# A change to a kernel

A Trainium2 kernel in Tile. Each change is traced through the code before it is run; then its result is given, and at the end why.

## The inputs

From the reference program:

~~~python
D_MODEL = 1024
BATCH = 1
SEQ = 256
DEPTH = 2
N_HEADS = 8
N_KV_HEADS = 2
HEAD_DIM = 64
ATTN_WIDTH = N_HEADS * HEAD_DIM
KV_WIDTH = N_KV_HEADS * HEAD_DIM
WINDOW = 128
ROT_DIM = HEAD_DIM // 4
ROPE_THETA = 500000.0
HGRN_HEADS = 4
HGRN_HEAD_DIM = 128
HGRN_WIDTH = HGRN_HEADS * HGRN_HEAD_DIM
CHUNK = 64
NORM_EPS = 1e-6
MASK_VALUE = -1e30
SPLITS = (ATTN_WIDTH, KV_WIDTH, KV_WIDTH, ATTN_WIDTH,
          HGRN_WIDTH, HGRN_WIDTH, HGRN_WIDTH, HGRN_WIDTH,
          D_MODEL, D_MODEL)
IN_WIDTH = 2 * ATTN_WIDTH + 2 * KV_WIDTH + 4 * HGRN_WIDTH + 2 * D_MODEL
DEPTH_2 = 1
N_ATT_HEADS = 8
ATT_WIDTH = N_ATT_HEADS * HEAD_DIM
Q_BLOCK = 128
CONV_WIDTH = 512
CONV_K = 3
N_GROUPS = 4
EXPERTS_PER_GROUP = 4
N_EXPERTS = N_GROUPS * EXPERTS_PER_GROUP
TOP_K_IN_GROUP = 2
D_EXPERT = 256
PLE_DIM = 256
EPS = 1e-6
NEG_INF = -1e30
PROJ_SIZES = (ATT_WIDTH, ATT_WIDTH, ATT_WIDTH, N_ATT_HEADS,
              CONV_WIDTH, CONV_WIDTH, CONV_WIDTH, D_MODEL, D_MODEL)
def setup_inputs(seed=0):
    out = dict(first_inputs(seed))
    for name, value in second_inputs(seed + 1).items():
        if name != "x":
            out[name + "_2"] = value
    return out
def setup_inputs(seed=0):
    import zlib
    import numpy as np
    out = dict(_drawn_inputs(seed))
    spreads = {}
    factors = {'attn_sinks': 8.0,
     'lb_logits': 6.515,
     'q_norm_g_2': 3.968,
     'k_norm_g_2': 4.785,
     'b_rg_2': 3.176,
     'b_re_2': 21.435,
     'ple_norm_g_2': 6.364}
    for name, (base, spread) in spreads.items():
        noise = np.random.default_rng([zlib.crc32(name.encode()), seed]).standard_normal(out[name].shape)
        drawn = base * np.exp(spread * noise) if base else spread * noise
        out[name] = __import__('jax').numpy.asarray(drawn.astype(out[name].dtype))
    for name, factor in factors.items():
        out[name] = (out[name] * factor).astype(out[name].dtype)
    return out
~~~

## The kernel

This version passes the check below. Parts that the changes do not touch are left out, as marked.

~~~python
from contextlib import ExitStack, contextmanager
from collections import deque
import numpy as np
import concourse.bass as bass
import concourse.tile as tile
from concourse import mybir
F32 = mybir.dt.float32
F32R = mybir.dt.float32r
I32 = mybir.dt.int32
AF = mybir.ActivationFunctionType
OP = mybir.AluOpType
AX = mybir.AxisListType
PSUM = bass.MemoryType.PSUM
SEQ = 256
DM = 1024
KT = DM // 128
EPS = 1e-6
NEG = -1e30
LEVELS = (1, 2, 4, 8, 16, 32)
# ... lines 20 to 25 stand in the diff
    a, b = i[:, None], i[None, :]
    cols, at = [], {}
    def put(name, arr):
        arr = np.asarray(arr, np.float32).reshape(128, -1)
        at[name] = (sum(c.shape[1] for c in cols), arr.shape[1])
        cols.append(arr)
    put("ident", a == b)
    put("ustrict", a < b)
    put("uincl", a <= b)
    put("zeros", np.zeros((128, 128)))
# ... lines 36 to 43 stand in the diff
    n_keep = sum(c.shape[1] for c in cols)
    put("masks", np.stack([(a // (2 * w) == b // (2 * w)) & (a % (2 * w) < w) & (b % (2 * w) >= w)
                           for w in LEVELS], 1))
    return np.concatenate(cols, 1), at, n_keep
class Weights:
    def __init__(self):
        self.parts, self.units, self.off = [], [], 0
    def add(self, tag, arr):
        arr = np.ascontiguousarray(arr).reshape(128, -1)
        self.units.append((tag, self.off, arr.shape[1]))
        self.parts.append(arr.reshape(-1))
        self.off += arr.size
    def rows(self, tag, m):
        k, n = m.shape
        per = min(2048 // n, k // 128)
        m = m.reshape(k // (128 * per), per, 128, n).transpose(0, 2, 1, 3)
        for u in m:
            self.add(tag, u)
# ... lines 62 to 67 left out
def lay_out(w_in, w_up_attn, w_up_hgrn, w_out, w_in_2, w_out_att_2, w_out_conv_2, w_o_2,
            w_gate_2, w_up_2, w_down_2, w_pg_2, w_ple_2):
    ws = Weights()
    for l in range(2):
# ... lines 72 to 80 left out
        ws.cols("uph", w_up_hgrn[l])
        ws.cols("ga", w[:, 3328:4352])
        ws.cols("upa", w_up_attn[l].reshape(2, 4, 64, DM).transpose(1, 0, 2, 3).reshape(512, DM))
        for c in range(2):
            ws.rows("out", w_out[l][:, c * 512:(c + 1) * 512])
    w = w_in_2[0]
    ws.rows("q", w[:, 0:512])
    ws.rows("k", w[:, 512:1024])
    for c in range(2):
        ws.add("v", w[:, 1024 + 260 * c:1284 + 260 * c].reshape(KT, 128, 260).transpose(1, 0, 2))
    ws.cols("cc", w[:, 2056:2568])
    ws.cols("cu", w[:, 2568:3080])
    ws.cols("cb", w[:, 1544:2056])
    ws.cols("gb", w[:, 4104:5128])
    ws.cols("uph", w_out_conv_2[0])
    ws.cols("ga", w[:, 3080:4104])
    ws.cols("upa", w_out_att_2[0])
# ... lines 98 to 108 stand in the diff
class Ctx:
    pass
@contextmanager
def ahead(g, n):
    tc = g.tc
    tc.cur_priority -= n
    g.off += n
    yield
    g.off -= n
    tc.cur_priority += n
def build(tc, h, units, at, n_keep, out):
    nc = tc.nc
    es = ExitStack()
    with es:
        g = Ctx()
        g.nc, g.tc, g.h, g.at = nc, tc, h, at
        g.off = 0
        g.wp = es.enter_context(tc.tile_pool(name="weights", bufs=1))
        g.keep = es.enter_context(tc.tile_pool(name="keep", bufs=1))
        g.acc = es.enter_context(tc.tile_pool(name="acc", bufs=4, space=PSUM))
        g.sm = es.enter_context(tc.tile_pool(name="sm", bufs=4, space=PSUM))
        g.units = units
# ... lines 131 to 133 left out
        with tc.tile_pool(name="first", bufs=1) as pool:
            g.p = pool
            last = second_mix(g, *first_block(g))
        with tc.tile_pool(name="moe", bufs=1, reuse_waits="tile") as pool:
            g.p = pool
            ple_out(g, out, moe(g, last))
def bcast(ap, n=128):
    return bass.AP(tensor=ap.tensor, offset=ap.offset, ap=[[0, n]] + [list(x) for x in ap.ap])
class Stream:
    RAW = 3
    def __init__(self, g):
        self.g = g
        self.loaded = self.split = self.taken = 0
        self.raw, self.half = {}, {}
        self.n = 2 * len(g.units)
        self.done = set()
        self.low = 0
# ... lines 151 to 163 stand in the diff
            else:
                for c in range(2):
                    s = slice(c * w // 2, (c + 1) * w // 2)
                    g.nc.sync.dma_start(out=t[:, s], in_=src[:, s])
            self.raw[self.loaded] = t
            self.loaded += 1
    def prepare(self, upto):
        g = self.g
        while self.split < min(upto, self.limit, self.low + self.bufs):
            i = self.split
            u, s = divmod(i, 2)
            self.load(u + self.RAW)
            w = g.units[u][2] // 2
            raw = self.raw[u][:, s * w:(s + 1) * w]
            hi = t4(g, "whi", F32R, (128, 1040))
            lo = t4(g, "wlo", F32R, (128, 1040))
            with ahead(g, -10), ExitStack() as es:
                for ins in self.behind:
                    es.enter_context(g.tc.issue_after(ins))
                a = g.nc.scalar.copy(hi[:, :w], raw)
                b = g.nc.vector.tensor_sub(lo[:, :w], raw, hi[:, :w].bitcast(F32))
            self.last = a, b
            self.half[i] = (hi, lo, w)
            if s:
                del self.raw[u]
            self.split += 1
    def pump(self):
        if self.split < self.low + self.bufs - self.slack:
            self.prepare(self.split + 1)
    def take(self, tag, n):
        i = self.taken
        assert self.g.units[i // 2][0] == tag, (tag, self.g.units[i // 2])
        self.taken += 1
        self.prepare(i + 1)
        hi, lo, w = self.half[i]
        v = lambda t: t[:, :w].rearrange("p (k c) -> p k c", c=n)
        return i, v(hi), v(lo)
    def free(self, i):
        self.done.add(i)
        del self.half[i]
        while self.low in self.done:
            self.low += 1
# ... lines 206 to 214 left out
    def __init__(self, hi, lo, have=()):
        self.hi, self.lo, self.have = hi, lo, set(have)
class Filler:
# ... lines 218 to 237 left out
    def until(self, gen):
        while gen in self.q:
            before = len(self.q)
# ... lines 241 to 244 left out
def mm3(g, out, wl, wr, first, last):
    nc = g.nc
    (ah, al), (bh, bl) = wl, wr
    nc.tensor.matmul(out, ah, bh, start=first, stop=False)
    nc.tensor.matmul(out, ah, bl, start=False, stop=False)
    nc.tensor.matmul(out, al, bh, start=False, stop=last)
def rows_job(g, specs, act, n, nk=KT, per=None, tile_first=False):
    hT, lT = act.hi, act.lo
    per = per or max(1, min(1024 // n, nk // 2))
    nh = nk // per
    def part(t, ps, j, hi, lo):
        s = slice(t * 128, (t + 1) * 128)
        for k in range(per):
            kk = j * per + k
            mm3(g, ps[:, :n], (hT[:, kk, s], lT[:, kk, s]), (hi[:, k], lo[:, k]), kk == 0, kk == nk - 1)
    if tile_first:
        held = {}
        for t in range(2):
            for tag, evac in specs:
                ps = g.acc.tile([128, 512], F32, tag="acc", name="acc")
# ... lines 265 to 277 left out
    else:
        for tag, evac in specs:
            while len(act.have) < 2:
                yield WAIT
            ps = [g.acc.tile([128, 512], F32, tag="acc", name="acc") for _ in range(2)]
            for jj in range(0, nh, 2):
                held = {}
# ... lines 285 to 296 left out
def cols_job(g, tag, act, ncol, evac, nk=KT):
# ... lines 298 to 301 left out
    hT, lT = act.hi, act.lo
    for c in range(ncol // 128):
        if c % 2 == 0:
            ps = g.acc.tile([128, 2, 256], F32, tag="acc", name="acc")
# ... lines 306 to 320 left out
def start(g, n_keep):
    nc, h = g.nc, g.h
    g.st = Stream(g)
# ... lines 324 to 329 left out
    def c(name, n=0):
        o, k = g.at[name]
        return g.const[:, o:o + (n or k)]
    g.c = c
    g.half = g.keep.tile([128, 8], F32, name="half")
# ... lines 335 to 339 left out
    ps = g.sm.tile([128, 512], F32, tag="s", name="warm")
    for i in range(n):
        g.nc.tensor.matmul(ps[:, 0:256], g.zero[:, 0:128], g.zero, start=True, stop=True)
def rsqrt_mean(g, out, ss, n, scale=1.0, eps=EPS):
# ... lines 344 to 346 left out
class MeanRoot:
    def __init__(self, g, x, scr, scale=1.0):
        self.g, self.x, self.scr, self.scale = g, x, scr, scale
        self.ss = g.p.tile([128, 2], F32, tag="ss", name="ss", bufs=2)
# ... lines 351 to 354 left out
        g, ss = self.g, self.ss
        r = g.p.tile([128, 1], F32, tag="rs", name="rs", bufs=2)
# ... lines 357 to 359 left out
def norm_scale(g, x, wb, h, r, behind=None):
# ... lines 361 to 369 left out
    ss = g.p.tile([128, 2], F32, tag="ss2", name="ss2")
# ... lines 371 to 378 left out
    for _ in range(2):
# ... lines 380 to 387 left out
def split_to(g, hi, lo, src):
    return g.nc.scalar.copy(hi, src), g.nc.vector.tensor_sub(lo, src, hi.bitcast(F32))
# ... lines 390 to 393 left out
        ps = g.sm.tile([128, 4, 128], F32, tag="s", name="tr")
        for k in range(4):
            nc.tensor.transpose(ps[:, k], src[:, (b + k) * 128:(b + k + 1) * 128], g.c("ident"))
        last = split_to(g, dst.hi[:, b:b + 4, s], dst.lo[:, b:b + 4, s], ps)
# ... lines 398 to 419 left out
        last = rest(0, False)
# ... lines 421 to 429 left out
        last = rest(t, True)
    return last
def load_row(g, tag, src, n=DM):
    t = g.p.tile([128, n], F32, tag=tag, name=tag, bufs=g.nwb if tag == "wb" else 1)
# ... lines 434 to 447 left out
    pos = k.tile([128, 2], I32, name="pos")
    nc.sync.dma_start(out=pos, in_=h["positions"][0].rearrange("(t p) -> p t", p=128))
    freq = k.tile([128, 8], F32, name="freq")
    half = np.arange(8, dtype=np.float32)
# ... lines 452 to 475 left out
    return g.p.tile(list(shape), dt, tag="t2", name=name, bufs=g.nt2)
def t4(g, name, dt=F32, shape=(128, 4, 256)):
    return g.mid.tile(list(shape), dt, tag="t4", name=name, bufs=g.nt4)
# ... lines 479 to 483 left out
def t8(g, name, dt=F32, shape=(128, 8, 256)):
    return g.mid.tile(list(shape), dt, tag="t8", name=name, bufs=4)
def silu2(g, out, x, scr):
    g.nc.scalar.activation(scr, x, AF.Tanh, scale=0.5)
# ... lines 488 to 491 left out
    wb = load_row(g, "wb", h["norm_w"][0])
    nc.sync.dma_start(out=g.x[1], in_=h["x"][0, 128:256, :])
    last = None
    for l in range(2):
        last = first_layer(g, l, wb, last)
        wb = load_row(g, "wb", h["norm_w"][1] if l == 0 else h["final_norm_w"])
# ... lines 498 to 514 left out
    both = Pair(g, "lb")
    ps = g.sm.tile([128, 4, 128], F32, tag="s", name="lbp")
    for a in range(4):
        nc.tensor.matmul(ps[:, a], g.c("ident")[0:4, a:a + 1].to_broadcast([4, 128]), g.lbr, start=True, stop=True)
    ps = ps.rearrange("p a d -> p (a d)")
# ... lines 520 to 524 left out
    hT = Act(t8(g, "hTh", F32R), t8(g, "hTl", F32R))
# ... lines 526 to 586 left out
    g.st.bufs, g.st.slack = 6, 1
    bT.hi, bT.lo = t4(g, "bTh", F32R), t4(g, "bTl", F32R)
# ... lines 589 to 592 left out
    aT = attention(g, l, qk, va, zT, jz)
    g.st.bufs, g.st.slack = 8, 0
# ... lines 595 to 602 left out
        g.nc.vector.scalar_tensor_tensor(s, s, 1.0, ps, op0=OP.add, op1=OP.mult)
# ... lines 604 to 609 left out
        nc.vector.scalar_tensor_tensor(s, s, 1.0, ps, op0=OP.add, op1=OP.mult)
        nc.vector.tensor_add(m, m, s)
        hi, lo = (x[:, 2 * c:2 * c + 2] for x in (g.mT.hi, g.mT.lo))
        nc.scalar.activation(hi, m, AF.Copy, scale=0.5)
        nc.vector.scalar_tensor_tensor(lo, m, 0.5, hi.bitcast(F32), op0=OP.mult, op1=OP.subtract)
# ... lines 615 to 618 left out
    hT, lT = g.mT.hi, g.mT.lo
    for c, ts in order:
        ps = {t: g.acc.tile([128, 512], F32, tag="acc", name="acc") for t in ts}
# ... lines 622 to 638 left out
    held = {}
    g.st.bufs, g.st.slack = 9, 0
    g.fl.all()
    if mixed:
        first, last = [(0, (0, 1)), (1, (0,))], [(1, (1,))]
    else:
        first, last = [(0, (0,)), (1, (0,))], [(0, (1,)), (1, (1,))]
# ... lines 646 to 653 left out
    for src, dst, name in ((f, F, "fTp"), (kin, K, "kTp")):
# ... lines 655 to 657 left out
                nc.tensor.transpose(ps[:, a], src[t][:, a * 128:(a + 1) * 128], g.c("ident"))
# ... lines 659 to 662 left out
        ts = slice(t * 128, (t + 1) * 128)
        ps = g.sm.tile([128, 4, 128], F32, tag="s", name="sc")
        for a in range(4):
            nc.tensor.matmul(ps[:, a], K[:, a, ts], qh[:, a, ts], start=True, stop=True)
        nc.vector.tensor_mul(A[:, 4 * t:4 * t + 4], ps, g.c("ident").unsqueeze(1).to_broadcast([128, 4, 128]))
# ... lines 668 to 670 left out
    t_all, at = t2(g, "T"), 0
    T2 = t2(g, "T2", shape=(128, 4, 128))
    for i, w in enumerate(LEVELS):
        ps = g.sm.tile([128, 8, 64], F32, tag="s", name="sc")
# ... lines 675 to 697 left out
    ps = g.sm.tile([128, 8, 64], F32, tag="s", name="sc")
# ... lines 699 to 705 left out
    ps = g.sm.tile([128, 4, 128], F32, tag="s", name="kdp")
    for a in range(4):
        nc.tensor.transpose(ps[:, a], K[:, a, 0:128], g.c("ident"))
# ... lines 709 to 712 left out
    ps = g.sm.tile([128, 4, 128], F32, tag="s", name="U")
# ... lines 714 to 719 left out
        ps = g.sm.tile([128, 4, 128], F32, tag="s", name="o")
# ... lines 721 to 754 left out
        flat = qk[t].rearrange("p h d -> p (h d)")
        ps = g.sm.tile([128, 4, 128], F32, tag="s", name="qTp")
        for j in range(4):
            nc.tensor.transpose(ps[:, j], flat[:, j * 128:(j + 1) * 128], g.c("ident"))
        nc.tensor.transpose(psk[:, t * 128:(t + 1) * 128], flat[:, 512:640], g.c("ident"))
        nc.scalar.copy(qT[:, :, t * 128:(t + 1) * 128], ps)
        nc.scalar.copy(kT[:, t * 128:(t + 1) * 128], psk[:, t * 128:(t + 1) * 128])
    aT = Act(t4(g, "aTh", F32R), t4(g, "aTl", F32R), (0, 1))
# ... lines 763 to 765 left out
        ts = slice(t * 128, (t + 1) * 128)
# ... lines 767 to 773 left out
        ps = g.sm.tile([128, 4, 128], F32, tag="s", name="aTp")
# ... lines 775 to 791 left out
        ps = [g.sm.tile([128, nh, n], F32, tag="s", name="S") for _ in range(2)]
# ... lines 793 to 795 left out
        for half in range(2):
# ... lines 797 to 809 left out
    for half in range(2):
        hs = slice(4 * half, 4 * half + 4)
# ... lines 812 to 821 left out
                nc.tensor.transpose(ps[:, j], P[:, 4 * half + j, b * 128:(b + 1) * 128], g.c("ident"))
# ... lines 823 to 825 left out
def second_mix(g, last, wf):
    nc, h, p, fl = g.nc, g.h, g.p, g.fl
    wb = load_row(g, "wb", h["attn_norm_g_2"][0])
# ... lines 829 to 833 left out
    cw = p.tile([128, 12], F32, name="cw")
    nc.sync.dma_start(out=cw, in_=h["conv_w"])
    nc.vector.tensor_mul(gq[:, 0:1], gq[:, 0:1], gq[:, 1:2])
    hT = Act(t8(g, "hTh", F32R), t8(g, "hTl", F32R))
# ... lines 838 to 900 left out
    for t in range(2):
        if t:
            fl.until(last)
        hh = double_norm(g, g.x[t], wf, wb)
# ... lines 905 to 908 left out
    g.st.bufs, g.st.slack = 6, 1
# ... lines 910 to 912 left out
        for half in range(2):
# ... lines 914 to 917 left out
    for t in range(2):
        ts = slice(t * 128, (t + 1) * 128)
        for src, dst in ((qn[t], qT), (kn[t], kT)):
            ps = g.sm.tile([128, 4, 128], F32, tag="s", name="qT2p")
            for j in range(4):
                nc.tensor.transpose(ps[:, j], src[:, j * 128:(j + 1) * 128], g.c("ident"))
# ... lines 924 to 929 left out
    B = t8(g, "B", shape=(128, 2, 8, 128))
    X = [t4(g, "X", shape=(128, 8, 128)), B[:, 1]]
    band = g.c("neg_band")[:, 128:256].unsqueeze(1).to_broadcast([128, 4, 128])
    for t in range(2):
        for half in range(2):
            hs = slice(4 * half, 4 * half + 4)
            ps = g.sm.tile([128, 4, 128], F32, tag="s", name="cum")
            nc.tensor.matmul(ps, g.c("ones"), L[t][:, half], start=True, stop=True)
# ... lines 938 to 940 left out
    for t in range(2):
        nk = t + 1
        ts = slice(t * 128, (t + 1) * 128)
        def dots(ps, j, hg):
            hs = slice(hg * 64, hg * 64 + 64)
# ... lines 946 to 954 left out
        ps = g.sm.tile([128, 4, 128], F32, tag="s", name="yTp")
# ... lines 956 to 962 left out
    g.st.bufs, g.st.slack = 8, 0
# ... lines 964 to 966 left out
def moe(g, last):
    nc, h, p, fl, tc = g.nc, g.h, g.p, g.fl, g.tc
    g.nwb = 1
    wb = load_row(g, "wb", h["ffn_norm_g_2"][0])
# ... lines 971 to 975 left out
    pt = p.tile([128, 2, 256], F32, tag="sig", name="pt", bufs=3)
    nc.sync.dma_start(out=pt, in_=h["p_2"][0, 0].rearrange("(t p) d -> p t d", p=128))
    pT = [p.tile([128, 2, 256], F32R, tag="sig", name=n, bufs=3) for n in ("pTh", "pTl")]
    ps = g.sm.tile([128, 2, 256], F32, tag="s", name="pTp")
    for t in range(2):
        for k in range(2):
            nc.tensor.transpose(ps[:, k, t * 128:(t + 1) * 128], pt[:, t, k * 128:(k + 1) * 128], g.c("ident"))
    split_to(g, pT[0], pT[1], ps)
    ple = g.ple = []
    def ple_job():
        held = [g.st.take("ple", 1024) for _ in range(2)]
        for t in range(2):
            ple.append(t4(g, f"ple{t}", shape=(128, DM)))
            s = slice(t * 128, (t + 1) * 128)
            for c in range(2):
                cs = slice(c * 512, (c + 1) * 512)
                ps = g.acc.tile([128, 512], F32, tag="acc", name="acc")
                for k, (_, hi, lo) in enumerate(held):
                    mm3(g, ps, (pT[0][:, k, s], pT[1][:, k, s]), (hi[:, 0, cs], lo[:, 0, cs]), k == 0, k == 1)
                nc.scalar.activation(ple[t][:, cs], ps, AF.Copy, scale=0.5)
                yield
        for i, _, _ in held:
            g.st.free(i)
# ... lines 999 to 1019 stand in the diff
        nc.vector.tensor_mul(xw[t][:, c], g.x[t][:, c], wb[:, c])
        ps = g.sm.tile([128, 4, 128], F32, tag="s", name="tr")
        for k in range(4):
            nc.tensor.transpose(ps[:, k], xw[t][:, (4 * b + k) * 128:(4 * b + k + 1) * 128], g.c("ident"))
        ins = nc.scalar.copy(h2T[:, 4 * b:4 * b + 4, ts], ps)
        for k in range(4 * b, 4 * b + 4):
            nc.tensor.matmul(psr[:, t], h2T[:, k, ts], wr[:, k], start=False, stop=(k == KT - 1), skip_group_check=True)
# ... lines 1027 to 1076 stand in the diff
        if b == 0:
            mr.append(MeanRoot(g, g.x[t], hh[t]))
        mr[t].half(b)
        return route(t, b)
    def end(t, moved):
        rs.append(mr[t].end())
        placed = choose(t)
        parts(t, moved, placed)
        combine(t)
    with ahead(g, -20):
        begin(0, 0)
        begin(1, 0)
        moved = begin(0, 1)
        fl.fill(2)
# ... lines 1091 to 1297 stand in the diff
    rs, held = [], {}
    for t in range(2):
        ts = slice(t * 128, (t + 1) * 128)
        xw = t4(g, "xw3", shape=(128, DM))
        with ahead(g, 100):
            for b in range(2):
                c = slice(b * 512, (b + 1) * 512)
                finish(t, b)
                nc.vector.tensor_mul(xw[:, c], g.x[t][:, c], g.wb[:, c])
                ps = g.sm.tile([128, 4, 128], F32, tag="s", name="tr")
                for k in range(4):
                    nc.tensor.transpose(ps[:, k], xw[:, (4 * b + k) * 128:(4 * b + k + 1) * 128], g.c("ident"))
                split_to(g, hT[0][:, 4 * b:4 * b + 4, ts], hT[1][:, 4 * b:4 * b + 4, ts], ps)
            mr = MeanRoot(g, g.x[t], xw, 4.0)
            for c in range(2):
                mr.half(c)
            rs.append(mr.end())
        for c in range(2):
            n = 256 if t and c else 512
            ps = [g.acc.tile([128, 512], F32, tag="acc", name="acc") for _ in range(512 // n)]
# ... lines 1318 to 1320 left out
            for q in range(512 // n):
                for j in range(4):
                    _, hi, lo = held[c, j]
                    for k in range(2):
                        kk = 2 * j + k
# ... lines 1326 to 1329 left out
                c2 = slice(c * 512 + q * n, c * 512 + (q + 1) * n)
# ... lines 1331 to 1334 left out
_WEIGHTS = ["w_in", "w_up_attn", "w_up_hgrn", "w_out", "w_in_2", "w_out_att_2", "w_out_conv_2", "w_o_2",
# ... lines 1336 to 1338 left out
def host_arrays(inputs):
    inputs = {k: np.asarray(v) for k, v in inputs.items()}
    ws = lay_out(**{n: inputs[n] for n in _WEIGHTS})
# ... lines 1342 to 1350 left out
def kernel(**inputs):
    import concourse.bacc as bacc
    from concourse.bass_utils import run_bass_kernel_spmd
    arrays, units, at, n_keep = host_arrays(inputs)
# ... lines 1355 to 1362 left out
~~~

## The check

Each version is built for the chip and then run in the instruction-level simulator with its race detector on. The run must end, and the outputs must be finite and agree with the reference within bounds. A version can fail by a data race, a semaphore race, a deadlock, NaN or inf, wrong values, a read of memory that it has not written, or a refusal by the build. The simulator fills memory that was never written with NaN and refuses most reads of bytes that still belong to an earlier tile. Tile gives a tile its slot at its first write; tiles of one tag take their slots in the order in which the code first writes them, while other ready work may be reordered; a deadlock over slots is found when the kernel is built. The race detector takes semaphore waits and drains, with what follows from them, as order. Queue order serves between TensorE's matmuls and transposes, except in the row-tile case below; on another engine it does not order a compute instruction's write after an earlier compute instruction's read, whatever the distance. It also counts as data races, when nothing orders them, two engines on one PSUM bank and 32-partition quadrant, reads included; two matmuls from different row tiles of one tiling mode into one bank and quadrant; and two Pool instructions in which different Q7 cores both read or both write the same 16 partitions, the cores being counted from each operand's start partition. A wait on an engine's compute instruction covers its earlier compute instructions. Most reads of SBUF or PSUM bytes last written under another tensor's name are refused, padding included.

## Change 1, to the kernel above

~~~diff
--- before.py
+++ after.py
@@ -20,6 +20,8 @@
 NL = len(LEVELS)
 NG, EG = 4, 4
 NE = NG * EG
+NP = NE // 2
+CAP = 64
 ENGINES = (mybir.EngineType.PE, mybir.EngineType.DVE, mybir.EngineType.Activation, mybir.EngineType.Pool, mybir.EngineType.SP)
 def constants():
     i = np.arange(128)
@@ -36,8 +38,7 @@
     put("neg_band", np.concatenate([np.where(b > a, 0.0, NEG), np.where(b <= a, 0.0, NEG)], 1))
     put("ones", np.ones((128, 128)))
     put("lstrict", a > b)
-    put("iota", np.broadcast_to(np.concatenate([b + 1024 * i for i in range(4)], 1), (128, 512)))
-    put("offs", np.broadcast_to(1024.0 * np.arange(4), (128, 4)))
+    put("iota", np.broadcast_to(b[:, :CAP] + 1, (128, CAP)))
     j, k = np.arange(4)[None, :], np.arange(4)[:, None]
     put("before", np.broadcast_to((j < k).reshape(1, 16), (128, 16)))
     put("prio", np.broadcast_to(4.0 - np.arange(4), (128, 4)))
@@ -98,11 +99,15 @@
     for c in range(2):
         ws.rows("out", w_o_2[0][:, c * 512:(c + 1) * 512])
     ws.rows("ple", w_ple_2[0])
-    for e in range(NE + 1):
-        if e < NE:
-            ws.rows("gu", np.concatenate([w_gate_2[0, e], w_up_2[0, e]], 1))
-        if e:
-            ws.rows("down", w_down_2[0, e - 1])
+    for q in range(NP + 1):
+        if q < NP:
+            gu = [np.concatenate([w_gate_2[0, e], w_up_2[0, e]], 1) for e in (2 * q, 2 * q + 1)]
+            for j in range(2):
+                for m in gu:
+                    ws.rows("gu", m[j * 512:(j + 1) * 512])
+        if q:
+            for e in (2 * q - 2, 2 * q - 1):
+                ws.rows("down", w_down_2[0, e])
     for c in range(2):
         ws.rows("pg", w_pg_2[0][:, c * 512:(c + 1) * 512])
     return ws
@@ -151,13 +156,50 @@
         self.bufs, self.slack = 9, 0
         self.behind = ()
         self.limit = self.n
+        tags = [u[0] for u in g.units]
+        self.plain0, self.plain1 = tags.index("gu"), tags.index("pg")
+        self.used, self.limit = self.plain0, 2 * self.plain0
+        self.pieces = {}
+    def fetch(self, ahead):
+        g = self.g
+        while self.loaded < min(self.used + ahead, self.plain1):
+            i = self.loaded
+            tag, off, w = g.units[i]
+            src = g.h["w_all"][off:off + 128 * w].rearrange("(p c) -> p c", p=128)
+            h = w // 2
+            if (i - self.plain0) % 4 == 0:
+                t = g.wp.tile([128, 2080], F32, tag="raw", name="raw", bufs=3)
+                g.nc.sync.dma_start(out=t[:, :w], in_=src)
+                self.pieces[i] = t[:, :h], t[:, h:w]
+            else:
+                self.pieces[i] = [t4(g, "wx", F32, (128, 1040))[:, :h] for _ in range(2)]
+                for c, t in enumerate(self.pieces[i]):
+                    g.nc.sync.dma_start(out=t, in_=src[:, c * h:(c + 1) * h])
+            self.loaded += 1
+    def plain(self, tag, n):
+        i = self.used
+        assert self.g.units[i][0] == tag
+        self.fetch(1)
+        self.used += 1
+        return [x.rearrange("p (k c) -> p k c", c=n) for x in self.pieces.pop(i)]
+    def refill(self):
+        self.fetch(12)
+        k = self.used + 12 - self.plain1
+        if self.loaded >= self.plain1 and k > 0:
+            if self.split < 2 * self.plain1:
+                self.split = self.low = self.taken = 2 * self.plain1
+                self.limit, self.bufs = self.n, 8
+            first = (self.plain1 - 12 - self.plain0) % 4
+            raws = len([j for j in range(k) if (j + first) % 4 == 0])
+            self.RAW = min(3, raws)
+            self.prepare(min(2 * self.plain1 + k - raws, 2 * self.plain1 + 2 * raws))
     def after(self, *ins):
         self.behind = [i.ins for i in ins]
     def load(self, upto):
         g = self.g
-        while self.loaded < min(upto, len(g.units)):
+        while self.loaded < min(upto, len(g.units) if self.used > self.plain0 else self.plain0):
             tag, off, w = g.units[self.loaded]
-            t = g.wp.tile([128, 2080], F32, tag="raw", name="raw", bufs=self.RAW)
+            t = g.wp.tile([128, 2080], F32, tag="raw", name="raw", bufs=3)
             src = g.h["w_all"][off:off + 128 * w].rearrange("(p c) -> p c", p=128)
             if self.loaded:
                 g.nc.sync.dma_start(out=t[:, :w], in_=src)
@@ -999,21 +1041,20 @@
     def small(name, shape, dt=F32):
         return p.tile([128] + list(shape), dt, name=name)
     g.st.bufs, g.st.slack = 10, 0
-    gu0 = 2 * [u[0] for u in g.units].index("gu")
-    g.st.limit = gu0 + 5
     prio = g.c("prio")
     hh, hl, xw, rs, D = [], [], [], [], []
     h2T = t8(g, "h2T")
     psr = g.sm.tile([128, 2, 20], F32, tag="s", name="psr")
-    psp = g.sm.tile([128, 3, 4], F32, tag="s", name="psp")
-    lg, oh, gd, pos = (small(n, s) for n, s in (("lg", (2, 20)), ("oh", (2, 4)), ("gd", (2, 4)), ("pos", (2, 4))))
-    slot = small("slot", (2,))
-    gm, key, gsum, comb = small("gm", (2,)), small("gk", (2, 4)), small("gsum", (2,)), small("comb", (2, 4, 4))
+    psp = g.sm.tile([128, 3, NE], F32, tag="s", name="psp")
+    lg, oh, gd = (small(n, s) for n, s in (("lg", (2, 20)), ("oh", (2, 4)), ("gd", (2, 4))))
+    gm, kg, gsum, comb = small("gm", (2,)), small("kg", (2, 4)), small("gsum", (2,)), small("comb", (2, 4, 4))
+    rank, sel, place = small("rank", (2, 4, 4)), small("sel", (2, 4, 4)), small("place", (2, NE))
     for t in range(2):
         xw.append(t4(g, f"xw{t}", shape=(128, DM)))
         hh.append(t4(g, f"hh{t}", F32R, (128, DM)))
         hl.append(t4(g, f"hl{t}", F32R, (128, DM)))
-        D.append(small(f"D{t}", (4, 128), F32R))
+        D.append(small(f"D{t}", (NE, CAP), F32R))
+    flat = lambda a: a.rearrange("p g e -> p (g e)")
     def route(t, b):
         c = slice(b * 512, (b + 1) * 512)
         ts = slice(t * 128, (t + 1) * 128)
@@ -1027,50 +1068,53 @@
         return ins
     def choose(t):
         nc.vector.scalar_tensor_tensor(lg[:, t], psr[:, t], rs[t], br, op0=OP.mult, op1=OP.add)
-        lt, m, kt = lg[:, t, 0:4], gm[:, t:t + 1], key[:, t]
+        lt, m, kt = lg[:, t, 0:4], gm[:, t:t + 1], kg[:, t]
+        le = lg[:, t, 4:20].rearrange("p (g e) -> p g e", e=4)
+        lj = le.unsqueeze(2).to_broadcast([128, 4, 4, 4])
+        li = le.unsqueeze(3).to_broadcast([128, 4, 4, 4])
+        beat, tie = small(f"beat{t}", (4, 4, 4)), small(f"tie{t}", (4, 4, 4))
         nc.vector.tensor_reduce(m, lt, op=OP.max, axis=AX.X)
+        nc.vector.tensor_tensor(tie, lj, li, op=OP.is_equal)
         nc.vector.tensor_scalar(gd[:, t], lt, m, None, op0=OP.subtract)
+        nc.vector.tensor_tensor(beat, lj, li, op=OP.is_gt)
         nc.vector.scalar_tensor_tensor(kt, gd[:, t], 0.0, prio, op0=OP.is_equal, op1=OP.mult)
+        nc.vector.tensor_mul(tie.rearrange("p g i j -> p g (i j)"), tie.rearrange("p g i j -> p g (i j)"),
+                             g.c("before").unsqueeze(1).to_broadcast([128, 4, 16]))
         nc.vector.tensor_reduce(m, kt, op=OP.max, axis=AX.X)
+        nc.vector.tensor_add(beat, beat, tie)
         nc.vector.tensor_scalar(oh[:, t], kt, m, None, op0=OP.is_equal)
+        nc.vector.tensor_reduce(rank[:, t], beat, op=OP.add, axis=AX.X)
+        nc.vector.scalar_tensor_tensor(sel[:, t], rank[:, t], 2.0, oh[:, t].unsqueeze(2).to_broadcast([128, 4, 4]),
+                                       op0=OP.is_lt, op1=OP.mult)
         if t == 0:
-            nc.tensor.matmul(psp[:, 0], g.c("ustrict"), oh[:, 0], start=True, stop=True)
-            nc.tensor.matmul(psp[:, 1], g.c("ones"), oh[:, 0], start=True, stop=False)
+            nc.tensor.matmul(psp[:, 0], g.c("ustrict"), flat(sel[:, 0]), start=True, stop=True)
+            nc.tensor.matmul(psp[:, 1], g.c("ones"), flat(sel[:, 0]), start=True, stop=False)
         else:
-            nc.tensor.matmul(psp[:, 1], g.c("ustrict"), oh[:, 1], start=False, stop=True)
-        nc.vector.tensor_add(pos[:, t], psp[:, t], g.c("offs"))
-        nc.vector.scalar_tensor_tensor(key[:, t], pos[:, t], 1.0, oh[:, t], op0=OP.mult, op1=OP.mult,
-                                       accum_out=slot[:, t:t + 1])
-        return nc.vector.tensor_scalar(D[t].rearrange("p g s -> p (g s)"), g.c("iota"), slot[:, t:t + 1], None,
-                                       op0=OP.is_equal)
+            nc.tensor.matmul(psp[:, 1], g.c("ustrict"), flat(sel[:, 1]), start=False, stop=True)
+        nc.vector.scalar_tensor_tensor(place[:, t], psp[:, t], 1.0, flat(sel[:, t]), op0=OP.add, op1=OP.mult)
+        for i in range(2):
+            e = slice(8 * i, 8 * i + 8)
+            last = nc.vector.tensor_tensor(D[t][:, e], place[:, t, e].unsqueeze(2).to_broadcast([128, 8, CAP]),
+                                           g.c("iota").unsqueeze(1).to_broadcast([128, 8, CAP]), op=OP.is_equal)
+        return last
     def parts(t, a, b):
         with tc.issue_after(a.ins), tc.issue_after(b.ins):
             nc.scalar.activation(hh[t], xw[t], AF.Copy, scale=rs[t])
             nc.vector.scalar_tensor_tensor(hl[t], xw[t], rs[t], hh[t].bitcast(F32), op0=OP.mult, op1=OP.subtract)
     def combine(t):
         le = lg[:, t, 4:20].rearrange("p (g e) -> p g e", e=4)
-        lj = le.unsqueeze(2).to_broadcast([128, 4, 4, 4])
-        li = le.unsqueeze(3).to_broadcast([128, 4, 4, 4])
-        m4, d, beat, tie = small(f"m4{t}", (4,)), small(f"d{t}", (4, 4)), small(f"beat{t}", (4, 4, 4)), small(f"tie{t}", (4, 4, 4))
-        rank, s4 = small(f"rank{t}", (4, 4)), small(f"s4{t}", (4,))
-        ge = small(f"ge{t}", (4,))
+        m4, d, s4, ge = small(f"m4{t}", (4,)), small(f"d{t}", (4, 4)), small(f"s4{t}", (4,)), small(f"ge{t}", (4,))
         ex = lambda a: a.unsqueeze(2).to_broadcast([128, 4, 4])
         nc.scalar.activation(ge, gd[:, t], AF.Exp, accum_out=gsum[:, t:t + 1])
         nc.vector.tensor_reduce(m4, le, op=OP.max, axis=AX.X)
         nc.vector.tensor_sub(d, le, ex(m4))
         nc.scalar.activation(d, d, AF.Exp)
-        nc.vector.tensor_tensor(tie, lj, li, op=OP.is_equal)
-        nc.vector.tensor_tensor(beat, lj, li, op=OP.is_gt)
-        nc.vector.tensor_mul(tie.rearrange("p g i j -> p g (i j)"), tie.rearrange("p g i j -> p g (i j)"),
-                             g.c("before").unsqueeze(1).to_broadcast([128, 4, 16]))
-        nc.vector.tensor_add(beat, beat, tie)
-        nc.vector.tensor_reduce(rank, beat, op=OP.add, axis=AX.X)
-        nc.vector.scalar_tensor_tensor(d, rank, 2.0, d, op0=OP.is_lt, op1=OP.mult)
+        nc.vector.scalar_tensor_tensor(d, rank[:, t], 2.0, d, op0=OP.is_lt, op1=OP.mult)
         nc.vector.tensor_reduce(s4, d, op=OP.add, axis=AX.X)
         nc.vector.tensor_scalar(s4, s4, gsum[:, t:t + 1], None, op0=OP.mult)
         nc.vector.reciprocal(s4, s4)
         nc.vector.tensor_mul(s4, s4, oh[:, t])
-        return nc.vector.tensor_mul(comb[:, t], d, ex(s4))
+        nc.vector.tensor_mul(comb[:, t], d, ex(s4))
     mr = []
     nc.tensor.matmul(psr.rearrange("p t c -> p (t c)"), g.c("ident"), g.c("zeros", 40), start=True, stop=True)
     def begin(t, b):
@@ -1091,207 +1135,182 @@
         end(0, moved)
         fl.until(last)
         fl.add(ple_job())
+        g.st.prepare(g.st.limit)
+        g.st.fetch(8)
         end(1, begin(1, 1))
     fl.all()
+    g.st.fetch(11)
     cnt = small("cnt", (1,))
     cnti = small("cnti", (1,), I32)
-    hs = [[t8(g, f"hs{i}", F32R, (128, 4, 512)) for _ in range(2)] for i in "hl"]
+    hs = [[t8(g, f"hs{i}", F32, (128, 4, 512)) for _ in range(2)] for i in range(2)]
+    slots = [d.rearrange("p e s -> p (e s)") for d in D]
     held = {}
-    def gather(k, t, i):
+    def gather(i, k, t, j):
         ks = slice(k * 128, (k + 1) * 128)
-        if t == 0 and i == 0:
+        if t == 0 and j == 0:
             held[k] = g.acc.tile([128, 512], F32, tag="acc", name="acc")
-        nc.tensor.matmul(held[k], (hh, hl)[i][t][:, ks], D[t].rearrange("p g s -> p (g s)"),
-                         start=(t == 0 and i == 0), stop=(t == 1 and i == 1))
-        if t and i:
-            return split_to(g, hs[0][k // 4][:, k % 4], hs[1][k // 4][:, k % 4], held[k])
-    for t, i in ((0, 0), (0, 1), (1, 0), (1, 1)):
+        nc.tensor.matmul(held[k], (hh, hl)[j][t][:, ks], slots[t][:, i * 512:(i + 1) * 512],
+                         start=(t == 0 and j == 0), stop=(t == 1 and j == 1))
+        if t and j:
+            copy = nc.vector.tensor_copy if k % 2 else nc.scalar.copy
+            copy(hs[i][k // 4][:, k % 4], held[k])
+    for t, j in ((0, 0), (0, 1), (1, 0), (1, 1)):
         for k in range(4):
-            gather(k, t, i)
+            gather(0, k, t, j)
     for k in range(4, KT):
-        for t, i in ((0, 0), (0, 1), (1, 0), (1, 1)):
-            last = gather(k, t, i)
-    g.st.limit = g.st.n
-    cs = small("cs", (4, 4))
-    DT = small("DT", (4, 256), F32R)
+        for t, j in ((0, 0), (0, 1), (1, 0), (1, 1)):
+            gather(0, k, t, j)
+    g.st.fetch(12)
+    cs = small("cs", (NP,))
+    DT = small("DT", (NP, 256), F32R)
     def to_slots():
         for t in range(2):
-            nc.tensor.matmul(psp[:, 2], g.c("ones"), oh[:, t], start=(t == 0), stop=(t == 1))
+            nc.tensor.matmul(psp[:, 2], g.c("ones"), flat(sel[:, t]), start=(t == 0), stop=(t == 1))
         nc.vector.tensor_reduce(cnt, psp[:, 2], op=OP.max, axis=AX.X)
         nc.vector.tensor_copy(cnti, cnt)
-        psc = g.sm.tile([128, 4, 4], F32, tag="s", name="psc")
-        for gi in range(NG):
+        psc = g.sm.tile([128, NP, 2], F32, tag="s", name="psc")
+        for q in range(NP):
             for t in range(2):
-                nc.tensor.matmul(psc[:, gi], D[t][:, gi].bitcast(F32), comb[:, t, gi], start=(t == 0), stop=(t == 1))
-        nc.vector.tensor_copy(cs, psc)
+                nc.tensor.matmul(psc[:, q], slots[t][:, q * 128:(q + 1) * 128].bitcast(F32),
+                                 flat(comb[:, t])[:, 2 * q:2 * q + 2], start=(t == 0), stop=(t == 1))
+        for i in range(2):
+            r = slice(64 * i, 64 * i + 64)
+            nc.vector.tensor_copy(cs[r], psc[r, :, i])
         for t in range(2):
-            ps = g.sm.tile([128, 4, 128], F32, tag="s", name="DTp")
-            for gi in range(NG):
-                nc.tensor.transpose(ps[:, gi], D[t][:, gi].bitcast(F32), g.c("ident"))
-            nc.scalar.copy(DT[:, :, t * 128:(t + 1) * 128], ps)
+            for b in range(2):
+                ps = g.sm.tile([128, 4, 128], F32, tag="s", name="DTp")
+                for q in range(4):
+                    o = (4 * b + q) * 128
+                    nc.tensor.transpose(ps[:, q], slots[t][:, o:o + 128].bitcast(F32), g.c("ident"))
+                nc.scalar.copy(DT[:, 4 * b:4 * b + 4, t * 128:(t + 1) * 128], ps)
     acc, hid, y = [], {}, {}
-    def gate_up(e, parts):
-        gi = e // EG
-        if 0 in parts:
-            hid[e] = g.sm.tile([128, 512], F32, tag="s", name="au") if e != 1 else g.acc.tile([128, 512], F32, tag="acc", name="au")
-        for j in parts:
-            if j == 9:
-                continue
-            i, hi, lo = g.st.take("gu", 512)
-            for k in range(2):
-                kk = 2 * j + k
-                ss = slice(gi * 128, (gi + 1) * 128)
-                mm3(g, hid[e], tuple(a[kk // 4][:, kk % 4, ss] for a in hs), (hi[:, k], lo[:, k]), kk == 0, kk == KT - 1)
-            g.st.free(i)
-            g.st.pump()
-            g.st.pump()
-        if 9 in parts:
-            ps = hid[e]
-            a = p.tile([128, 256], F32, tag="hid", name="hid", bufs=2)
-            nc.scalar.activation(a, ps[:, 0:256], AF.Silu)
-            nc.vector.scalar_tensor_tensor(a, a, cs[:, gi, e % EG:e % EG + 1], ps[:, 256:512],
-                                           op0=OP.mult, op1=OP.mult)
-            hid[e] = a
-    def turn(e):
+    def gate_up(q, j):
+        if j == 0:
+            hid[q] = g.sm.tile([128, 512], F32, tag="s", name="au")
+        w = [g.st.plain("gu", 512) for _ in range(2)]
+        for k in range(4):
+            kk = 4 * j + k
+            for i in range(2):
+                half, o = divmod(2 * q + i, 8)
+                nc.tensor.matmul(hid[q][64 * i:64 * i + 64], hs[half][kk // 4][:, kk % 4, o * 64:(o + 1) * 64],
+                                 w[i][k // 2][:, k % 2], start=(kk == 0), stop=(kk == KT - 1), skip_group_check=True)
+        g.st.refill()
+    def product(q):
+        ps = hid[q]
+        a = p.tile([128, 256], F32, tag="hid", name="hid", bufs=2)
+        nc.scalar.activation(a, ps[:, 0:256], AF.Silu)
+        nc.vector.scalar_tensor_tensor(a, a, cs[:, q:q + 1], ps[:, 256:512], op0=OP.mult, op1=OP.mult)
+        hid[q] = a
+    def turn(q):
         ps = g.sm.tile([128, 2, 128], F32, tag="s", name="hTp")
         for k in range(2):
-            nc.tensor.transpose(ps[:, k], hid[e][:, k * 128:(k + 1) * 128], g.c("ident"))
-        hT = (p.tile([128, 2, 128], F32R, tag="hidh", name="hidh", bufs=2),
-              p.tile([128, 2, 128], F32R, tag="hidl", name="hidl", bufs=2))
-        split_to(g, hT[0], hT[1], ps)
-        hid[e] = hT
-    def down(e):
-        gi = e // EG
-        if e % EG == 0:
-            y[gi] = [g.sm.tile([128, 512], F32, tag="s", name="y") for _ in range(2)]
-        hT = hid.pop(e)
-        w = []
-        order = [(c, k) for c in range(2) for k in range(2)] if e == NE - 1 else [(c, k) for k in range(2) for c in range(2)]
-        for n, (c, k) in enumerate(order):
-            while len(w) <= k:
-                w.append(g.st.take("down", 1024))
-            i, hi, lo = w[k]
+            nc.tensor.transpose(ps[:, k], hid[q][:, k * 128:(k + 1) * 128], g.c("ident"))
+        hid[q] = p.tile([128, 2, 128], F32, tag="hidT", name="hidT", bufs=2)
+        nc.scalar.copy(hid[q], ps)
+    def down(q):
+        hT = hid.pop(q)
+        w = [g.st.plain("down", 1024) for _ in range(2)]
+        y[q] = t4(g, "yh", F32R, (128, DM)), t4(g, "yl", F32R, (128, DM))
+        for c in range(2):
             c2 = slice(c * 512, (c + 1) * 512)
-            mm3(g, y[gi][c], (hT[0][:, k], hT[1][:, k]), (hi[:, 0, c2], lo[:, 0, c2]),
-                e % EG == 0 and k == 0, e % EG == EG - 1 and k == 1)
-            if (c, k) in (order[1], order[3]) and e < NE - 1:
-                g.st.free(i)
-                g.st.pump()
-                g.st.pump()
-        if e % EG == EG - 1:
-            out = (t4(g, "yh", F32R, (128, DM)), t4(g, "yl", F32R, (128, DM)))
-            for c in range(2):
-                c2 = slice(c * 512, (c + 1) * 512)
-                last = split_to(g, out[0][:, c2], out[1][:, c2], y[gi][c])
-            y[gi] = out
-        if e == NE - 1:
-            g.st.limit = g.st.n
-            g.st.after(*last)
-            for i, _, _ in w:
-                g.st.free(i)
-    def scatter(gi, t):
+            ps = g.sm.tile([128, 512], F32, tag="s", name="y")
+            for k in range(2):
+                for i in range(2):
+                    nc.tensor.matmul(ps[64 * i:64 * i + 64], hT[:, k, 64 * i:64 * i + 64], w[i][k][:, 0, c2],
+                                     start=(k == 0), stop=(k == 1), skip_group_check=True)
+            split_to(g, y[q][0][:, c2], y[q][1][:, c2], ps)
+        g.st.refill()
+    def scatter(q, t):
         if not acc:
             acc.extend([g.acc.tile([128, 512], F32, tag="acc", name="acc") for _ in range(2)] for _ in range(2))
         ts = slice(t * 128, (t + 1) * 128)
         for c in range(2):
             c2 = slice(c * 512, (c + 1) * 512)
-            for k in range(2):
-                nc.tensor.matmul(acc[t][c], DT[:, gi, ts], y[gi][k][:, c2],
-                                 start=(gi == 0 and k == 0), stop=(gi == NG - 1 and k == 1))
+            for i in range(2):
+                nc.tensor.matmul(acc[t][c], DT[:, q, ts], y[q][i][:, c2],
+                                 start=(q == 0 and i == 0), stop=(q == NP - 1 and i == 1))
     def finish(t, c):
         if c == 0:
-            scatter(NG - 1, t)
+            scatter(NP - 1, t)
         c2 = slice(c * 512, (c + 1) * 512)
         nc.vector.tensor_add(g.x[t][:, c2], g.x[t][:, c2], acc[t][c])
+    tc.mark_branch_hint_location("past", "LikelyTaken", engines=list(ENGINES))
+    to_slots()
+    gate_up(0, 0)
+    gate_up(0, 1)
+    product(0)
+    for k in range(KT):
+        for t, j in ((0, 0), (0, 1), (1, 0), (1, 1)):
+            gather(1, k, t, j)
+    overflow(g, cnti, wb, rs, place, comb)
     g.wb = load_row(g, "wb", h["ple_norm_g_2"][0])
-    g.st.bufs = 6
-    tc.mark_branch_hint_location("past", "LikelyTaken", engines=list(ENGINES))
-    gate_up(0, (0, 1))
-    to_slots()
-    gate_up(0, (2, 3, 9))
-    gate_up(1, (0, 1))
-    g.st.after()
-    overflow(g, cnti, hh, hl, pos, oh, comb)
-    g.st.bufs, g.st.slack = 10, 0
-    g.st.limit = g.st.n - 8 + 3
-    for e in range(NE):
-        if e + 1 < NE and e:
-            gate_up(e + 1, (0, 1))
-        turn(e)
-        if e + 1 < NE:
-            gate_up(e + 1, (2, 3, 9))
-        if e % EG == 0 and e:
+    for q in range(NP):
+        if q + 1 < NP:
+            gate_up(q + 1, 0)
+        turn(q)
+        if q + 1 < NP:
+            gate_up(q + 1, 1)
+            product(q + 1)
+        if q:
             for t in range(2):
-                scatter(e // EG - 1, t)
-        down(e)
+                scatter(q - 1, t)
+        down(q)
     return finish
-def overflow(g, cnti, hh, hl, pos, oh, comb):
+def overflow(g, cnti, wb, rs, place, comb):
     nc, h, p, tc = g.nc, g.h, g.p, g.tc
     first = [i for i, u in enumerate(g.units) if u[0] == "gu"]
     second = [i for i, u in enumerate(g.units) if u[0] == "down"]
     n = nc.values_load(cnti[0:1, 0:1], min_val=0, max_val=SEQ)
-    with tc.If(n > 128, label="past"):
-        D, DT = [], p.tile([128, 256], F32R, tag="oDT", name="oDT")
+    with tc.If(n > CAP, label="past"):
+        hT = [t4(g, "ohT") for _ in range(2)]
+        cw = []
         for t in range(2):
-            sel = p.tile([128, 2, 4], F32, tag="osel", name="osel", bufs=2)
-            d = p.tile([128, 128], F32R, tag="oD", name="oD", bufs=2)
-            nc.vector.scalar_tensor_tensor(sel[:, 1], pos[:, t], -128.0, g.c("offs"), op0=OP.add, op1=OP.subtract)
-            nc.vector.tensor_mul(sel[:, 0], sel[:, 1], oh[:, t])
-            nc.vector.scalar_tensor_tensor(sel[:, 1], sel[:, 1], 0.0, oh[:, t], op0=OP.is_ge, op1=OP.mult)
-            r = p.tile([128, 2], F32, tag="or", name="or", bufs=2)
-            nc.vector.tensor_reduce(r, sel, op=OP.add, axis=AX.X)
-            nc.vector.tensor_scalar(d, g.c("iota", 128), r[:, 0:1], r[:, 1:2], op0=OP.is_equal, op1=OP.mult)
-            D.append(d)
-            ps = g.sm.tile([128, 128], F32, tag="s", name="oDTp")
-            nc.tensor.transpose(ps, d.bitcast(F32), g.c("ident"))
-            nc.scalar.copy(DT[:, t * 128:(t + 1) * 128], ps)
-        hs = [t4(g, n, F32R, (128, KT, 128)) for n in ("ohsh", "ohsl")]
-        for k in range(KT):
-            ks = slice(k * 128, (k + 1) * 128)
-            ps = g.sm.tile([128, 128], F32, tag="s", name="oacc")
-            for i, (t, a) in enumerate(((0, hh), (1, hh), (0, hl), (1, hl))):
-                nc.tensor.matmul(ps, a[t][:, ks], D[t], start=(i == 0), stop=(i == 3))
-            split_to(g, hs[0][:, k], hs[1][:, k], ps)
-        cs = p.tile([128, NE], F32, tag="ocs", name="ocs")
-        ps = g.sm.tile([128, NE], F32, tag="s", name="ocsp")
-        for t in range(2):
-            nc.tensor.matmul(ps, D[t].bitcast(F32), comb[:, t].rearrange("p g e -> p (g e)"),
-                             start=(t == 0), stop=(t == 1))
-        nc.vector.tensor_copy(cs, ps)
+            ts = slice(t * 128, (t + 1) * 128)
+            xw = t4(g, "oxw", shape=(128, DM))
+            nc.vector.tensor_mul(xw, g.x[t], wb)
+            for b in range(2):
+                ps = g.sm.tile([128, 4, 128], F32, tag="s", name="otr")
+                for k in range(4):
+                    nc.tensor.transpose(ps[:, k], xw[:, (4 * b + k) * 128:(4 * b + k + 1) * 128], g.c("ident"))
+                nc.scalar.copy(hT[b][:, :, ts], ps)
+            w = p.tile([128, NE], F32, tag="ocw", name="ocw", bufs=2)
+            nc.vector.scalar_tensor_tensor(w, place[:, t], CAP + 0.5, comb[:, t].rearrange("p g e -> p (g e)"),
+                                           op0=OP.is_gt, op1=OP.mult)
+            nc.vector.tensor_scalar(w, w, rs[t], None, op0=OP.mult)
+            cw.append(w)
         def weights(u, s):
             _, off, w = g.units[u]
-            raw = p.tile([128, 512], F32, tag="oraw", name="oraw")
-            hi = p.tile([128, 512], F32R, tag="ohi", name="ohi")
-            lo = p.tile([128, 512], F32R, tag="olo", name="olo")
+            raw = p.tile([128, 512], F32, tag="sig", name="oraw", bufs=3)
             src = h["w_all"][off:off + 128 * w].rearrange("(p c) -> p c", p=128)
             nc.sync.dma_start(out=raw, in_=src[:, s * 512:(s + 1) * 512])
-            split_to(g, hi, lo, raw)
-            return hi, lo
-        out = (t4(g, "oyh", F32R, (128, DM)), t4(g, "oyl", F32R, (128, DM)))
+            return raw
         for e in range(NE):
-            au = g.sm.tile([128, 512], F32, tag="s", name="oau")
+            q, i = divmod(e, 2)
+            au = [g.sm.tile([128, 512], F32, tag="s", name="oau") for _ in range(2)]
             for k in range(KT):
-                mm3(g, au, (hs[0][:, k], hs[1][:, k]), weights(first[2 * e + k // 4], k % 4), k == 0, k == KT - 1)
-            a = p.tile([128, 256], F32, tag="oa", name="oa")
-            nc.scalar.activation(a, au[:, 0:256], AF.Silu)
-            nc.vector.scalar_tensor_tensor(a, a, cs[:, e:e + 1], au[:, 256:512], op0=OP.mult, op1=OP.mult)
-            ps = g.sm.tile([128, 2, 128], F32, tag="s", name="ohTp")
-            for k in range(2):
-                nc.tensor.transpose(ps[:, k], a[:, k * 128:(k + 1) * 128], g.c("ident"))
-            hT = (p.tile([128, 2, 128], F32R, tag="ohTh", name="ohTh"),
-                  p.tile([128, 2, 128], F32R, tag="ohTl", name="ohTl"))
-            split_to(g, hT[0], hT[1], ps)
+                w = weights(first[4 * q + 2 * (k // 4) + i], k % 4)
+                for t in range(2):
+                    nc.tensor.matmul(au[t], hT[k // 4][:, k % 4, t * 128:(t + 1) * 128], w, start=(k == 0), stop=(k == KT - 1))
+            aT = []
+            both = p.tile([128, 2, 256], F32, tag="sig", name="oa", bufs=3)
+            for t in range(2):
+                a = both[:, t]
+                nc.scalar.activation(a, au[t][:, 0:256], AF.Silu, scale=rs[t])
+                nc.vector.scalar_tensor_tensor(a, a, cw[t][:, e:e + 1], au[t][:, 256:512], op0=OP.mult, op1=OP.mult)
+                ps = g.sm.tile([128, 2, 128], F32, tag="s", name="oaTp")
+                for k in range(2):
+                    nc.tensor.transpose(ps[:, k], a[:, k * 128:(k + 1) * 128], g.c("ident"))
+                aT.append(p.tile([128, 2, 128], F32, tag="hidT", name="oaT", bufs=2))
+                nc.scalar.copy(aT[t], ps)
             for c in range(2):
                 c2 = slice(c * 512, (c + 1) * 512)
-                ps = g.sm.tile([128, 512], F32, tag="s", name="oy")
+                ps = [g.sm.tile([128, 512], F32, tag="s", name="oy") for _ in range(2)]
                 for k in range(2):
-                    mm3(g, ps, (hT[0][:, k], hT[1][:, k]), weights(second[e], 2 * k + c), k == 0, k == 1)
-                split_to(g, out[0][:, c2], out[1][:, c2], ps)
+                    w = weights(second[e], 2 * k + c)
+                    for t in range(2):
+                        nc.tensor.matmul(ps[t], aT[t][:, k], w, start=(k == 0), stop=(k == 1))
                 for t in range(2):
-                    ps = g.sm.tile([128, 512], F32, tag="s", name="ox")
-                    for k in range(2):
-                        nc.tensor.matmul(ps, DT[:, t * 128:(t + 1) * 128], out[k][:, c2], start=(k == 0), stop=(k == 1))
-                    nc.vector.tensor_add(g.x[t][:, c2], g.x[t][:, c2], ps)
+                    nc.vector.tensor_add(g.x[t][:, c2], g.x[t][:, c2], ps[t])
 def ple_out(g, out, finish):
     nc, h, p = g.nc, g.h, g.p
     hT = t8(g, "h3h", F32R), t8(g, "h3l", F32R)
~~~

### Trace

1. Hunks in order.
- Constants: `NP = 8`, `CAP = 64`; "iota" shrinks from 512 to 64 columns holding 1..64, and "offs" goes.
- Layout: expert weights are ordered by pairs, "down" trailing by one pair.
- `Stream`: adds `fetch`, `plain`, `refill`; limits `load` and splitting to units before "gu"; uses tags "raw" (3) and "t4".
- `moe` tiles: `psp` becomes [128,3,16]; `D` is [128,16,64] F32R; `rank`, `sel`, `place` are added.
- `choose`/`combine`: top-2 ranks move into `choose`; slots become per expert.
- Expert loop: `hs` is four F32 t8 tiles, `cs` [128,8], `DT` [128,8,256]; matmuls write 64-partition halves.
- `overflow`: a dense per-expert pass, sharing tags "sig" and "hidT".

2. Does consumption match layout? A gu block is 512x512, so `per = min(2048 // 512, 4)` = 4, one unit 2048 wide. Down is 256x1024, per 2, again one unit of 2048. Layout: q=0 gives four gu; q=1 gives four gu then down of experts 0,1; q=8 gives only down of 14,15. Consumption: `gate_up(0,0)`, `gate_up(0,1)` take four; trip q=0 takes four gu then `down(0)` two; trip q=7 takes only `down(7)`. They match, 48 units. Each piece is 1024 wide: gu gives two k per piece, so `w[i][k // 2][:, k % 2]` fits; down gives one, so `w[i][k][:, 0, c2]` fits.

3. Can the raw slots cycle? Every fourth plain unit uses "raw". At lookahead 12, three raws are live. Unit 12 is fetched by the `refill` after `gate_up(0, 0)` and needs unit 0's slot, which the just-written matmuls read; the release precedes the demand. `fetch(8)` comes after `prepare(g.st.limit)`, so the last old unit, ple, is loaded and split first: `loaded` has reached `plain0`, since `load` is capped there until `used` grows.

4. Can the t4 slots cycle? `fetch(8)` takes 6 x 2 = 12 slots before `hl[1]` is written. Live with them at most: xw0, xw1, hh0, hl0, hh1, and four for the two ple halves, so 21, then 22. After `fl.all()` the ple halves and both xw are released; hh/hl 4, ple 2, pieces 16 then 18 make 24. The pair loop has 18 pieces, 2 ple and up to 4 yh/yl, again 24. Inside the If it is 18 + 2 + `ohT` 2 + `oxw` 2 = 24. The previous settings asked for 10 halves (`bufs` 10), so 20 tiles, ple 2 and yh/yl 2, making 24 at peak, though halves could wait. `g.nt4` is in a left-out line; the printed lines show no certain shortage.

5. Does the changeover to "pg" work? `used` moves by 2, so `k` runs 2,4,...,12. `first = 36 % 4 = 0`; raws are 1,1,2,2,3,3.
- k=2: `prepare` to one half, RAW 1, loads `plain1` only, into the raw slot of the unit consumed at j=0; one hi/lo pair fits j=1's two freed slots.
- k=6: two more halves, RAW 2, loads plain1+1 and plain1+2. One goes to j=4's slot and one to plain1's own slot, whose two splits are already written.
- k=10: six halves, loads the last unit; j=8's slot is free.
`taken` is set to `2 * plain1`, so the later `take` finds "pg". There are four pg units, eight halves, and `bufs` 8 covers them. No cycle.

6. Are placements right? `sel = (rank < 2) * oh`. `psp[:, 0]` is the strict prefix over tile 0; `psp[:, 1]` is the total of tile 0 plus the strict prefix of tile 1. `place = (psp + 1) * sel` gives 0 for unselected, 1.. for selected. Comparing with 1..64 leaves unselected tokens and ranks above 64 without a slot. All 1024 columns of `D[t]` are written by the two `e` slices. The start on `psp[:, 1]` clears bits after group 0 has ended; nothing starts in that bank before the tile-1 addition. `psp[:, 2]` starts only afterwards.

7. Is the expert accumulation legal? `hid[q][64 * i:64 * i + 64]` takes a 128x64 stationary operand and N=512 fp32, one bank. The two interleaved groups have starts open in one bank. The Trainium skill's PSUM page says a first matmul clears bits over the bank times the 32-partition quadrants written, and groups in different quadrants are independent. Here i=0 covers quadrants 0-1 and i=1 covers 2-3. K is 128, so no different row tiles arise; these are column tiles, which that page allows in one bank together. `down` is the same with i inside k. Operand types agree: `hs` and pieces F32; `hT` F32.

8. Are `hs` sound? Four t8 tiles follow h2T in a tag of 4. First writes go hs[0][0], hs[0][1], hs[1][0], hs[1][1], the code order; the last one can use h2T's slot, read only by routing matmuls already written. `gather(1, ...)` comes after `gate_up(0)`, which reads only `hs[0]`. hh, hl and `slots` are all F32R. Empty slots come out as zero, not unwritten.

9. Does `cs` pair correctly? `psc[:, q]` gives each of 128 slots two expert weights; rows 64i.. keep column i. Input and output start on the same partition 0 or 64, with one PSUM input. `DT` block q holds slots 128q..128q+127 transposed; scatter contracts them with `y[q]`, whose rows are the same slots. `y` is two halves of d-model hi/lo: `split_to` writes both c halves before scatter reads.

10. PSUM slots: "s" has four. The loop holds au(q+1), hTp(q) and two y; each has its evacuation in the code before a fifth is demanded. `to_slots` holds psp, psc and DTp. In the If: two au plus transposes, then two oy, with au read before. "acc": gathers end before `acc.extend` takes four.

11. Does overflow compute the remainder? `first[4 * q + 2 * (k // 4) + i]` and `second[e]` follow step 2. `ohT` holds x times wb transposed, unscaled; Silu gets `scale=rs[t]`, and `cw` carries rs for the up half. Selection `place > 64.5` is disjoint from slots 1..64. `wb` must still be there: `g.wb = load_row` now follows `overflow`, with one buffer. `rs` has two buffers and both tiles are the live ones until `ple_out`. "sig" with 3: pt/pT users ended at `fl.all()`; oraw and `both` rotate, `both` being read before the third later raw. hT is complete before g.x is changed.

12. Space: D grows 4096 B and DT 4096 B; hid-related tags shrink 2048 B, and the old overflow tags (oDT 1024, oD 1024, oraw/ohi/olo 6144, oa 1024, ohTh/ohTl 2048) go. Iota saves 1792 B. The net is a reduction.

13. Weighing: the routing, weight order and slots close. The riskiest new access is the pair of interleaved half-bank accumulations, closed by the quadrant rule in step 7; the riskiest resource is t4, which stays at 24 against a previous demand of 24, with the bound itself unseen. Forecast: it is expected to pass, with a deadlock over t4 slots as the main residual risk.

Verdict before the run: it passes the check (chance of passing: 75 in 100).

### Result

The version passed the check. It also gave the right result on a Trainium2 chip.

## Why change 1 passed

A near version deadlocked:

~~~text
DeadlockException: Deadlock detected!
Tile wb_7551 (needed by I-7552, InstDMACopy from kernel.py::476) is waiting for a slot of tag 'wb' (without tag= or offset=, a tile's tag is its name) of pool 'moe' (bufs=1); all of that tag's slots are held by wb_5857.
Tile oa_6401 (needed by I-6330, BassTileConditionalBlock from kernel.py::1264) is waiting for a slot of tag 'hid' of pool 'moe' (bufs=2); only 1 of that tag's slots is held (by hid_6265), but this control-flow block can't start until as many are free as its body uses.
[cut]
~~~

From that version to this one:

~~~diff
--- before.py
+++ after.py
@@ -1293,6 +1293,7 @@
                     nc.tensor.matmul(au[t], hT[k // 4][:, k % 4, t * 128:(t + 1) * 128], w, start=(k == 0), stop=(k == KT - 1))
             aT = []
+            both = p.tile([128, 2, 256], F32, tag="sig", name="oa", bufs=3)
             for t in range(2):
-                a = p.tile([128, 256], F32, tag="hid", name="oa", bufs=2)
+                a = both[:, t]
                 nc.scalar.activation(a, au[t][:, 0:256], AF.Silu, scale=rs[t])
                 nc.vector.scalar_tensor_tensor(a, a, cw[t][:, e:e + 1], au[t][:, 256:512], op0=OP.mult, op1=OP.mult)
~~~

The likeliest place to break is the entry of `with tc.If(n > CAP, label="past")`. As the message puts it, this control-flow block can't start until as many of tag 'hid''s slots are free as its body uses.

`product(0)` runs before `overflow`, and outside `product` its "hid" tile is read only by `turn(0)`, after the block. One of the two "hid" slots stays held across it, since `turn(0)` first writes hTp, an "s" tile, which has to follow the body's "s" tiles. In the near version the body wrote `tag="hid", name="oa", bufs=2` for both tiles, so it needed two. The build reports "only 1 of that tag's slots is held (by hid_6265)", which is `product(0)`'s tile: only `product` names a tile "hid", and only `product(0)` is called before the block. The block waited for a release that comes after it. The `wb` wait follows likely from this: wb_5857 is read in the body by `nc.vector.tensor_mul(xw, g.x[t], wb)`, so the later `load_row` cannot have its one slot.

Here `both = p.tile([128, 2, 256], F32, tag="sig", name="oa", bufs=3)` removes "hid" from the body. The "sig" users pt and pT are read before the block, and outside the body "hidT" is first written in `turn(0)`, after the block, so both tags can be free at entry.

The trace in hindsight. The forecast was right, but apart from t4 in step 4 and `wb` and `rs` in step 11, no step asked which tiles stay live across the If. Step 11 comes nearest: "pt/pT users ended at `fl.all()`" frees "sig" at entry, yet the step then checks rotation only, and no step sets `product(0)`'s "hid" tile against the body.

On recount, no printed line makes a step false: 48 plain units, the `k` and raws sequence, 24 t4 slots in the pair loop and at the If, and the byte changes hold. Step 4 rests on left-out lines: `g.nt4`, and `MeanRoot` writing `hh[1]` as scratch in `begin(1, 0)`, before `fetch(8)`. The pass settles the t4 doubt of steps 4 and 13 for this build.

To carry over. When a Tile conditional body takes pool tags, count per tag the slots used by the tiles first written in its body, and check that many are free at entry, counting as held the tiles written before the block and still used in it or after it.
